# A change to a kernel

A Trainium2 kernel in raw Bass. Each change is traced through the code before it is run; then its result is given, and at the end why.

## The inputs

From the reference program:

~~~python
D_MODEL = 1024
BATCH = 1
SEQ = 256
DEPTH = 1
HEAD_DIM = 64
ROT_DIM = HEAD_DIM // 4
ROPE_THETA = 500000.0
N_HEADS_A = 8
MOBA_BLOCK = 256
MOBA_TOPK = 3
MOBA_CHUNK = 64
DIL_PAIRS = ((128, 1), (512, 4), (2048, 16))
HEADS_PER_GROUP_B = 4
N_HEADS_B = HEADS_PER_GROUP_B * len(DIL_PAIRS)
WIDTH_A = N_HEADS_A * HEAD_DIM
WIDTH_B = N_HEADS_B * HEAD_DIM
WIDTH_B_OUT = HEADS_PER_GROUP_B * HEAD_DIM
IN_COLS = 3 * WIDTH_A + 3 * WIDTH_B + 2 * D_MODEL
N_EXPERTS = 32
TOP_K = 4
D_FF = D_MODEL
SWIGLU_LIMIT = 7.0
SWIGLU_ALPHA = 1.702
EXPERT_BLOCK = 128
NORM_EPS = 1e-5
kernel_name = "moba_dilated_gated_moe_hybrid"
_drawn_inputs = setup_inputs
def setup_inputs(seed: int = 0) -> dict:
    key = jax.random.key(seed)
    ks = jax.random.split(key, 20)
    f32 = jnp.float32
    nrm = lambda k, shape, s: jax.random.normal(k, shape, f32) * s
    L, D, E, F = DEPTH, D_MODEL, N_EXPERTS, D_FF
    return {
        "x": nrm(ks[0], (BATCH, SEQ, D), 1.0),
        "ln_mix_g": 1.0 + nrm(ks[1], (L, D), 0.02),
        "w_in": nrm(ks[2], (L, D, IN_COLS), D ** -0.5),
        "b_gate_a": nrm(ks[3], (L, D), 0.02),
        "b_gate_b": nrm(ks[4], (L, D), 0.02),
        "w_o_a": nrm(ks[5], (L, WIDTH_A, D), WIDTH_A ** -0.5),
        "w_o_b": nrm(ks[6], (L, WIDTH_B_OUT, D), WIDTH_B_OUT ** -0.5),
        "w_out": nrm(ks[7], (L, D, D), D ** -0.5),
        "ln_ffn_g": 1.0 + nrm(ks[8], (L, D), 0.02),
        "w_router": nrm(ks[9], (L, D, E), D ** -0.5),
        "b_router": nrm(ks[10], (L, E), 0.01),
        "w_gate": nrm(ks[11], (L, E, D, F), D ** -0.5),
        "b_gate": nrm(ks[12], (L, E, F), 0.01),
        "w_up": nrm(ks[13], (L, E, D, F), D ** -0.5),
        "b_up": nrm(ks[14], (L, E, F), 0.01),
        "w_down": nrm(ks[15], (L, E, F, D), F ** -0.5),
        "b_down": nrm(ks[16], (L, E, D), 0.01),
        "ln_final_g": 1.0 + nrm(ks[17], (D,), 0.02),
    }
def setup_inputs(seed=0):
    import zlib
    import numpy as np
    out = dict(_drawn_inputs(seed))
    spreads = {}
    factors = {'b_gate_a': 8.0,
     'b_gate_b': 21.472,
     'b_gate': 23.994,
     'b_up': 34.946,
     'b_down': 22.798,
     'ln_final_g': 23.799,
     'ln_mix_g': 2.675,
     'b_router': 3.093}
    for name, (base, spread) in spreads.items():
        noise = np.random.default_rng([zlib.crc32(name.encode()), seed]).standard_normal(out[name].shape)
        drawn = base * np.exp(spread * noise) if base else spread * noise
        out[name] = __import__('jax').numpy.asarray(drawn.astype(out[name].dtype))
    for name, factor in factors.items():
        out[name] = (out[name] * factor).astype(out[name].dtype)
    return out
~~~

## The kernel

This version passes the check below. Parts that the changes do not touch are left out, as marked.

~~~python
from contextlib import ExitStack
import concourse.bass as bass
from concourse import mybir
P = 128
D = 1024
KT = D // P
SEQ = 256
NB = SEQ // P
HD = 64
HEADS_A = 8
HEADS_G = 4
DILATIONS = (1, 4, 16)
# ... lines 13 to 19 left out
EPS = 1e-5
E = 32
TOP_K = 4
SLOTS = 64
MAX_OVER = SEQ * TOP_K // (SLOTS + 1)
# ... lines 25 to 30 left out
FAR = 4096.0
# ... lines 32 to 39 left out
CHUNK = 512
QK_CHUNKS = {0: 0, 1: 4, 3: 8, 4: 12, 5: 16}
V_CHUNKS = {2: (0, 512), 6: (512, 512), 7: (1024, 256)}
GATE_CHUNK0 = 8
# ... lines 44 to 51 stand in the diff
def shape_constants():
    import numpy as np
    c = np.zeros((P, N_CONST), np.float32)
    row, col = np.arange(P)[:, None], np.arange(P)[None, :]
    c[:, C_ID:C_ID + P] = row == col
    c[:, C_TRI:C_TRI + P] = row < col
    c[:, C_ONE:C_ONE + P] = 1.0
# ... lines 59 to 64 stand in the diff
        ang = (np.arange(P) + P * b).astype(np.float32)[:, None] * inv.astype(np.float32)[None, :]
        cos, sin = np.cos(ang).astype(np.float32), np.sin(ang).astype(np.float32)
        c[:, C_COS + b * ROT:C_COS + (b + 1) * ROT] = np.concatenate([cos, cos], 1)
        c[:, C_SIN + b * ROT:C_SIN + (b + 1) * ROT] = np.concatenate([-sin, sin], 1)
    m = np.full((P, N_MASK), HIDE, np.float32)
    for b in range(NB):
        keys = P * (b + 1)
        back = (row + P * b) - np.arange(keys)[None, :]
# ... lines 73 to 78 left out
def layer(nc, x, ln_mix_g, w_in, b_gate_a, b_gate_b, w_o_a, w_o_b, w_out, ln_ffn_g, w_router, b_router,
# ... lines 80 to 83 left out
    def sem(name):
        return ctx.enter_context(nc.semaphore(name))
    with ctx:
        wg_at = nc.sbuf_base + (-nc.sbuf_base) % 32
        wg = sb("wg", [P, KT, D])
        wu = sb("wu", [P, KT, D])
        wd = sb("wd", [P, KT, D])
# ... lines 91 to 98 left out
        xs = sb("xs", [P, NB, D])
# ... lines 100 to 113 left out
        work = sb("work", [P, 4608])
# ... lines 115 to 124 left out
        cst = sb("cst", [P, N_CONST])
# ... lines 126 to 134 left out
        stat = sb("stat", [P, 64])
# ... lines 136 to 138 left out
        y_out, g_fin = ring[0][:, 0:NB, :], ring[8][:, 0, :]
# ... lines 140 to 145 left out
        b_dn = [y_bufs[1][0:E, 512 * h:512 * h + 512] for h in range(2)]
        x_g = o_t[:, 3:5, :].rearrange("p a t -> p (a t)").rearrange("p (k c) -> p k c", c=SLOTS)
        a_t = o_t[:, 0:2, :].rearrange("p a t -> p (a t)").rearrange("p (k c) -> p k c", c=SLOTS)
        sel_t = o_t[:, 2, :]
        sel = work[:, 0:128].rearrange("p (b c) -> p b c", c=SLOTS)
        pick_bias = nc.alloc_sbuf_tensor_at("pick_bias", [P, 2 * SLOTS], F32R, offset=work_at + 128 * 4)
        bias_hi = nc.alloc_sbuf_tensor_at("bias_hi", [P, 2, 512], F32R, offset=gates_at)
        sel_p = work[:, 1536:1792].rearrange("p (b c) -> p b c", c=2 * SLOTS)
        iota_o = work[:, 256:320]
        pick = [work[:, at:at + 128].rearrange("p (k e) -> p k e", e=E) for at in (384, 512)]
        pick_p = work[:, 640:768].rearrange("p (k e) -> p k e", e=E)
        logits = work[:, 768:832].rearrange("p (b e) -> p b e", e=E)
        chosen = work[:, 832:896].rearrange("p (b e) -> p b e", e=E)
        prob = work[:, 896:960].rearrange("p (b e) -> p b e", e=E)
        pos = work[:, 960:1024].rearrange("p (b e) -> p b e", e=E)
        prob_t = work[0:E, 1024:1280]
        tab = work[0:E, 1280:1344]
        offs = work[:, 1344:1360]
        top_v = work[:, 1400:1416]
        top_f = work[:, 1416:1424]
        top_e = work[:, 1424:1432]
        top_i = sb("top_i", [P, NB, 8], U32)
        over_i = sb("over_i", [1, 20], I32)
        ps = ctx.enter_context(nc.psum_tensor("ps", [P, 8, 512], F32))
        G, U, X, DN, Y = 0, 1, 2, 3, 4
        PROJ = ((0, 1), (4, 5))
        MIX = (0, 1, 6, 7)
        ident = cst[:, C_ID:C_ID + P]
# ... lines 174 to 179 stand in the diff
        ld_first = [sem(f"ld_first{q}") for q in range(PARTS)]
        ld_chunk = [sem(f"ld_chunk{s}") for s in range(4)]
        ld_wo, ld_wout, ld_gfin, ld_bdn = sem("ld_wo"), sem("ld_wout"), sem("ld_gfin"), sem("ld_bdn")
        ld_ring = [sem(f"ld_ring{s}") for s in range(RING)]
# ... lines 184 to 190 stand in the diff
        x_turned, h_ready, h_lo_ready = sem("x_turned"), sem("h_ready"), sem("h_lo_ready")
        hi_ready, lo_ready = sem("hi_ready"), sem("lo_ready")
        proj_done, proj_read = sem("proj_done"), sem("proj_read")
        rot_step, rotated = sem("rot_step"), sem("rotated")
# ... lines 195 to 200 left out
        mix_step, mix_ready = sem("mix_step"), sem("mix_ready")
        res_ready = sem("res_ready")
        ld_bias, bias_hi_ready, bias_lo_ready = sem("ld_bias"), sem("bias_hi_ready"), sem("bias_lo_ready")
# ... lines 204 to 214 stand in the diff
        sel_step, g_step, u_step, selp_step = sem("sel_step"), sem("g_step"), sem("u_step"), sem("selp_step")
# ... lines 216 to 222 stand in the diff
        win_v = w_in[0].rearrange("(k p) n -> p k n", p=P)
        row_v = [t[0].rearrange("(k p) -> k p", p=P) for t in (ln_mix_g, b_gate_a, b_gate_b)]
        expert_v = [t[0].rearrange("e (j p r) f -> e j p r f", p=P, r=RUN) for t in (w_gate, w_up, w_down)]
# ... lines 226 to 252 left out
        def _(sp):
            sp.dma_start(xs[:, 0, :], x_v[0]).then_inc(ld_x[0], 16)
            def chunk(c):
                if c >= 4:
                    sp.wait_ge(proj_done, NB * (c - 3))
# ... lines 258 to 260 left out
            def piece(n, e):
                m, j = n % PIECES // 2, n % 2
                sp.dma_start(ring[n % RING][:], expert_v[m][e, j]).then_inc(ld_ring[n % RING], 16)
            sp.dma_start(cst[:], consts).then_inc(ld_cst, 16)
            for q in range(PARTS):
                sp.dma_start(slots[0][:, 2 * q:2 * q + 2, :], win_v[:, 2 * q:2 * q + 2, 0:CHUNK]).then_inc(ld_first[q], 16)
            sp.dma_start(xs[:, 1, :], x_v[1]).then_inc(ld_x[1], 16)
            for c in range(1, 4):
                chunk(c)
            for r in range(1, 3):
                sp.dma_start(rows[8 * r:8 * r + 8, :], row_v[r]).then_inc(ld_rows, 16)
            sp.dma_start(rows_f[:], ln_ffn_g[0].rearrange("(j c) -> j c", c=RUN * P)).then_inc(ld_rows, 16)
            chunk(4)
            sp.dma_start(msk, masks).then_inc(ld_msk, 16)
            for part in range(2):
                for h in range(2):
                    at = 2 * E * part + E * h
                    sp.dma_start(bias_raw[at:at + E, 0, :], b_gate[0][:, 512 * h:512 * h + 512]).then_inc(ld_bias, 16)
                    sp.dma_start(bias_raw[at:at + E, 1, :], b_up[0][:, 512 * h:512 * h + 512]).then_inc(ld_bias, 16)
            sp.dma_start(w_rt[:].rearrange("p (j r) e -> p j r e", r=RUN), w_router[0].rearrange("(j p r) e -> p j r e", p=P, r=RUN))\
              .then_inc(ld_small, 16)
            sp.dma_start(b_rt[:], b_router.broadcast_to([P, E])).then_inc(ld_small, 16)
            for c in range(5, N_CHUNKS):
                chunk(c)
            sp.wait_ge(gate_done, 8)
            sp.dma_start(woa, w_o_a[0].rearrange("(k p) n -> p k n", p=P)).then_inc(ld_wo, 16)
            sp.dma_start(wob, w_o_b[0].rearrange("(k p) n -> p k n", p=P)).then_inc(ld_wo, 16)
            for h in range(2):
                sp.wait_ge(gate_done, 12 + 4 * h)
                sp.dma_start(wo[:, 4 * h:4 * h + 4, :], w_out[0].rearrange("(k p) n -> p k n", p=P)[:, 4 * h:4 * h + 4, :])\
                  .then_inc(ld_wout, 16)
            sp.wait_ge(scored, N_UNITS)
            sp.wait_ge(row_max, n_soft[N_UNITS])
            piece(0, 0)
            sp.wait_ge(pv_done, N_UNITS // 2)
            piece(1, 0)
            sp.wait_ge(oproj_done, KT)
            for n in range(2, 6):
                piece(n, 0)
            sp.wait_ge(mix_ready, KT)
            piece(6, 1)
            for h in range(2):
                sp.wait_ge(wo_used, h + 1)
                piece(7 + h, 1)
            for h in range(2):
                sp.dma_start(b_dn[h], b_down[0][:, 512 * h:512 * h + 512]).then_inc(ld_bdn, 16)
            sp.wait_ge(logit_done, NB)
            piece(9, 1)
            for n in range(RING, E * PIECES):
                sp.wait_ge(pieces_used, n - RING + 1)
                piece(n, n // PIECES)
            sp.wait_ge(pieces_used, E * PIECES - 3)
            sp.dma_start(g_fin, ln_final_g.rearrange("(a d) -> a d", a=1).broadcast_to([P, D])).then_inc(ld_gfin, 16)
            sp.wait_ge(over_ready, 1)
            count = sp.value_load(over_i[0:1, 16:17], min_val=0, max_val=MAX_OVER)
            with sp.If(count > 0):
                with sp.Fori(0, count) as k:
                    e = sp.value_load(over_i[0:1, bass.ds(k, 1)], min_val=0, max_val=E - 1)
                    for q in range(PIECES):
                        sp.wait_ge(pieces_used, (k + E - 1) * PIECES + q + 1)
# ... lines 321 to 327 stand in the diff
        def _(pool):
            pool.memset(stat[:, 60:62], -0.5).then_inc(neg_half, 1)
            pool.wait_ge(neg_half, 1)
            for n in range(3 * NB):
                pool.wait_ge(var_ready, n + 1)
                pool.tensor_tensor(stat[:, 12 + n:13 + n], stat[:, 6 + n:7 + n], stat[:, 60:61], ALU.pow)\
                    .then_inc(rstd_ready, 1)
        @block.scalar
        def _(act):
            act.dma_start(rows[0:8, :], row_v[0]).then_inc(ld_mix, 16)
            def split_hi(c, q):
                n = V_CHUNKS[c][1] if c in V_CHUNKS else CHUNK
                act.activation(w_hi[:, c % 2, 2 * q:2 * q + 2, 0:n], slots[c % 4][:, 2 * q:2 * q + 2, 0:n], ACT.Copy)\
# ... lines 341 to 354 left out
            act.activation(work[:, 1024:2048], xs[:, 1, :], ACT.Square, accum_out=stat[:, 1:2]).then_inc(sq_act, 1)
            split_hi_chunk(1)
            qk_seen = 0
            for c in range(8):
                for b in range(NB):
                    act.wait_ge(proj_done, NB * c + b + 1)
                    if c in QK_CHUNKS:
                        if qk_seen >= 2:
                            act.wait_ge(qk_turned, qk_seen - 1)
                        act.activation(stage[b], ps[:, PROJ[c % 2][b], :], ACT.Copy).then_inc(proj_read, 1)
                        qk_seen += 1
                    else:
                        at, n = V_CHUNKS[c]
                        act.activation(v_tok[:, b, at:at + n], ps[:, PROJ[c % 2][b], 0:n], ACT.Copy).then_inc(proj_read, 1)
# ... lines 369 to 374 left out
            def exps(u):
                for n, (b, at, w, _m) in enumerate(unit_rows(u)):
                    s = n_soft[u] + n
                    act.wait_ge(row_max, s + 1)
                    act.activation(probs[u % 2][:, at:at + w], masked[u % 2][:, at:at + w], ACT.Exp,
                                   bias=stat[:, 20 + (s % 4):21 + (s % 4)], scale=SCALE,
                                   accum_out=stat[:, 24 + (s % 4):25 + (s % 4)]).then_inc(exp_done, 1)
            def evac_o(t):
                act.wait_ge(pv_done, tile_end[t] + 1)
                act.activation(o_t[:, t, :], ps[:, 6 + t % 2, 0:SEQ], ACT.Copy).then_inc(o_ready, 1)
            act.wait_ge(ld_bias, 16 * 8)
            act.activation(bias_hi[2 * E:P], bias_raw[2 * E:P], ACT.Copy).then_inc(bias_hi_ready, 1)
            act.activation(bias_tab[0:2 * E], bias_raw[0:2 * E], ACT.Copy).then_inc(bias_hi_ready, 1)
            act.wait_ge(cols_ready, 2)
            act.wait_ge(bias_lo_ready, 1)
# ... lines 390 to 403 left out
            def split_o(t0, t1):
                act.wait_ge(o_ready, t1)
                act.activation(o_hi[:, t0:t1, :], o_t[:, t0:t1, :], ACT.Copy).then_inc(o_hi_ready, 1)
# ... lines 407 to 409 left out
            split_hi(N_CHUNKS + 1, 1)
            evac_o(5)
            split_o(5, 6)
# ... lines 413 to 418 stand in the diff
                               bias=stat[:, 30 + b:31 + b], accum_out=stat[:, 32 + b:33 + b]).then_inc(rt_exp, 1)
            def item_sigmoid(n):
                act.wait_ge(g_ready, n + 1)
                act.activation(sig, g_act, ACT.Sigmoid, scale=ALPHA).then_inc(sig_done, 1)
            def turned_selection(pairs, bank=DN):
                act.wait_ge(sel_turned, pairs)
                act.activation(sel_t, ps[:, bank, 0:SEQ], ACT.Copy).then_inc(sel_t_ready, 1)
            def gathered_out(n):
                act.wait_ge(gathered, n + 1)
                act.activation(x_rows, ps[:, X, :], ACT.Copy).then_inc(x_rows_ready, 1)
            def turned_activation(n):
                act.wait_ge(a_turned, n + 1)
                act.activation(a_t.rearrange("p (h j) c -> p j h c", h=2),
                               ps[:, G, :].rearrange("p (j h c) -> p j h c", h=2, c=SLOTS), ACT.Copy)\
                   .then_inc(a_t_ready, 1)
            def item_out(n, side, y_pair):
                act.wait_ge(pieces_used, n * PIECES + 6)
                for h in range(2):
                    act.activation(y_pair[SLOTS * side:SLOTS * side + SLOTS, 512 * h:512 * h + 512],
                                   ps[SLOTS * h:SLOTS * h + SLOTS, DN, :], ACT.Copy).then_inc(y_ready, 1)
            def pair(i, first=False, last=False):
                for side in range(2):
# ... lines 441 to 446 left out
                    if last and side:
                        turned_selection(E // 2, bank=X)
# ... lines 449 to 451 left out
            act.wait_ge(prob_turned, 1)
            act.activation(prob_t, ps[0:E, DN, 0:SEQ], ACT.Copy).then_inc(prob_t_ready, 1)
# ... lines 454 to 458 left out
            count = act.value_load(over_i[0:1, 16:17], min_val=0, max_val=MAX_OVER)
            with act.If(count > 0):
                with act.Fori(0, count) as k:
                    n = k + E
                    gathered_out(n)
                    item_sigmoid(n)
# ... lines 465 to 476 stand in the diff
                n = in_ap.shape[0]
                return pe.transpose(out_ap, in_ap, ident[0:n, 0:n])
            pe.wait_ge(ld_cst, 16)
# ... lines 480 to 498 left out
            def lo_by_hi(c, b, bank, n, last=False):
                pe.wait_ge(h_lo_ready, 2 * (b + 1))
                for k in range(KT):
                    mm = pe.matmul(ps[:, bank, 0:n], h_lo[:, b, k, :], w_hi[:, c % 2, k, 0:n],
                                   start=False, stop=(last and k == KT - 1))
# ... lines 504 to 587 left out
            def weigh_values(q):
# ... lines 589 to 592 left out
                for n in range(len(unit_blocks(2 * q))):
                    for u in (2 * q, 2 * q + 1):
                        (b, at, kb, v, first, last) = unit_blocks(u)[n]
                        half = unit_out(u)[1]
                        mm = pe.matmul(ps[HD * half:HD * half + HD, 6 + t % 2, P * b:P * b + P],
                                       v_tok[:, kb, v:v + HD], p_t[u % 2][:, at:at + P], start=first, stop=last,
                                       skip_group_check=True)
# ... lines 600 to 628 left out
            for m in range(KT):
# ... lines 630 to 636 left out
                mixer_product(m, range(4, 6), slice(SEQ, 2 * SEQ)).then_inc(oproj_done, 1)
            pe.wait_ge(ld_wout, 32)
            def out_product(b, h, ks=range(KT)):
                for k in ks:
                    if b == 0 and h == 0:
                        pe.wait_ge(mix_ready, k + 1)
                    mm = pe.matmul(ps[:, 2 + 2 * b + h, :], mix_t[:, k, P * b:P * b + P],
                                   wo[:, k, 512 * h:512 * h + 512], start=(k == 0), stop=(k == KT - 1))
                    if (b, h) == (1, 1) and k % 4 == 3:
                        mm.then_inc(wo_used, 1)
                if k == KT - 1 and (b, h) != (1, 1):
                    mm.then_inc(wout_done, 1)
            def turn_residual(b, h):
                pe.wait_ge(res_ready, 2 * b + h + 1)
                if b == 1:
                    pe.wait_ge(h_ready, 4 + h + 1)
                for k in range(4):
                    mm = turn(ps[:, 6 + h, P * k:P * k + P], every_fourth(xs[:, b, 512 * h:512 * h + 512], k))
                mm.then_inc(x_turned, 1)
            def logits_of(b, ks=range(KT)):
                for k in ks:
                    if k % 4 == 0:
                        pe.wait_ge(h_ready, 4 + 2 * b + k // 4 + 1)
                    mm = pe.matmul(ps[:, b, 0:E], h_t[:, k, P * b:P * b + P], w_rt[:, k, :],
                                   start=(k == 0), stop=(k == KT - 1))
                if k == KT - 1:
                    mm.then_inc(logit_done, 1)
            low, high = range(0, 4), range(4, KT)
            for b in range(NB):
                for h in range(2):
                    out_product(b, h, low)
# ... lines 668 to 701 stand in the diff
                return mm
            def turn_gathered(n):
                pe.wait_ge(x_rows_ready, n + 1)
                turn_rows(X, x_rows).then_inc(xg_turned, 1)
            def turn_activation(n):
                pe.wait_ge(act_ready, n + 1)
                turn_rows(G, a_rows).then_inc(a_turned, 1)
            def product(m, e, bank, lhs, bias=True, again=None):
                if bias:
                    if m == 0:
                        pe.wait_ge(pick_ready, e + 1)
                    pe.matmul(ps[:, bank, :], pick_bias[:], bias_tab[:, m, :], start=True, stop=False, skip_group_check=True)
                    if m == 0:
                        pe.wait_ge(xg_ready, e + 1)
                for j in range(2):
                    n = (E if again is not None else e) * PIECES + 2 * m + j
                    pe.wait_ge(ld_ring[n % RING], (n // RING + 1 if again is None else again + (n // RING + 1)) * 16)
                    for r in range(RUN):
                        k = RUN * j + r
                        for h in range(2):
                            mm = pe.matmul(ps[SLOTS * h:SLOTS * h + SLOTS, bank, :], lhs[:, k, :],
                                           ring[n % RING][:, r, 512 * h:512 * h + 512],
                                           start=(k == 0 and not bias), stop=(k == KT - 1), skip_group_check=True)
                    mm.then_inc(pieces_used, 1)
            def down(n, again=None):
                product(2, n, DN, a_t, bias=False, again=again)
            def turn_selection(pairs, outputs, bank=DN):
                if bank == DN:
# ... lines 730 to 734 left out
            def combine(pairs, slots, y_pair, bs=range(NB)):
                pe.wait_ge(sel_t_ready, pairs)
                for b in bs:
                    for h in range(2):
                        mm = pe.matmul(ps[:, Y + 2 * b + h, :], sel_t[0:slots, P * b:P * b + P],
# ... lines 740 to 746 stand in the diff
            mm.then_inc(prob_turned, 1)
            turn_gathered(0)
            pe.wait_ge(nov_ready, 1)
            pe.wait_ge(prob_t_ready, 1)
            pe.matmul(ps[0:E, DN, 0:1], tri[0:E, 0:E], tab[:, 32:33], start=True, stop=True).then_inc(ostart_done, 1)
            def pair(i, first=False, last=False):
                for side in range(2):
                    n = i * 2 + side
                    product(0, n, G, x_g)
                    if not (last and side):
                        gather(n + 1)
                    if side == 0 and not first:
                        turn_selection(i, i * 4)
                    product(1, n, U, x_g)
                    if side == 0 and first:
                        pe.wait_ge(tab_ready, 1)
                        pe.matmul(ps[:, DN, 0:33], ones[0:E, :], tab[:, 0:33], start=True, stop=True).then_inc(tab_done, 1)
# ... lines 764 to 767 left out
                    if last and side:
                        turn_selection(E // 2, 2 * E, bank=X)
                    turn_activation(n)
                    if side == 0 and first:
                        pe.wait_ge(over_ready, 1)
                    elif side == 1:
                        pe.wait_ge(y_ready, i * 4 + 2)
# ... lines 775 to 785 stand in the diff
            pair(E // 2 - 1, last=True)
            pe.wait_ge(y_ready, 2 * E)
            combine(E // 2, P, y_bufs[(E // 2 - 1) % 2])
            count = pe.value_load(over_i[0:1, 16:17], min_val=0, max_val=MAX_OVER)
            with pe.If(count > 0):
                with pe.Fori(0, count) as k:
                    n = k + E
                    gather(n)
                    turn_gathered(n)
                    product(0, n, G, x_g, again=k)
                    product(1, n, U, x_g, again=k)
# ... lines 797 to 800 left out
                    combine(k + (E // 2 + 1), SLOTS, y_bufs[0])
        @block.vector
        def _(dve):
            def variance(n):
                dve.tensor_scalar(stat[:, 6 + n:7 + n], stat[:, n:n + 1], 1.0 / D, EPS, ALU.mult, ALU.add)\
                   .then_inc(var_ready, 1)
            def normalise(n, b):
                dve.wait_ge(rstd_ready, n + 1)
                dve.tensor_scalar(xn[:, b, :], xs[:, b, :], stat[:, 12 + n:13 + n], None, ALU.mult)\
                   .then_inc(xn_ready, 1)
            dve.wait_ge(ld_x[0], 16)
            dve.tensor_tensor_reduce(work[:, 0:1024], xs[:, 0, :], xs[:, 0, :], 1.0, 0.0, ALU.mult, ALU.add,
                                     stat[:, 0:1]).then_inc(sq_done, 1)
# ... lines 814 to 821 left out
            def input_out(b):
                for h in range(2):
                    dve.wait_ge(x_turned, 2 * b + h + 1)
                    dve.tensor_tensor(h_hi[:, b, 4 * h:4 * h + 4, :],
                                      ps[:, 2 + 2 * b + h, :].rearrange("p (k t) -> p k t", t=P),
                                      spread(cols[:, 4 * h:4 * h + 4], (4, P)), ALU.mult).then_inc(h_ready, 1)
                for h in range(2):
                    dve.wait_ge(h_ready, 2 * b + h + 1)
                    for k in range(4 * h, 4 * h + 4):
                        ins = dve.scalar_tensor_tensor(h_lo[:, b, k, :], ps[:, 2 + 2 * b + h, P * (k % 4):P * (k % 4) + P],
# ... lines 832 to 840 left out
            dve.wait_ge(sq_act, 1)
# ... lines 842 to 858 left out
            for c in range(8):
# ... lines 860 to 866 left out
                if c in QK_CHUNKS:
                    for b in range(NB):
# ... lines 869 to 876 left out
                        dve.tensor_tensor(ra, s[:, :, 0:ROT], cos.broadcast_to([P, 8, ROT]), ALU.mult).then_inc(rot_step, 1)
# ... lines 878 to 883 left out
                        dve.tensor_tensor(s[:, :, 0:ROT], ra, rb, ALU.add).then_inc(rotated, 1)
# ... lines 885 to 890 left out
            def row_maxima(u):
# ... lines 892 to 897 left out
                for n, (b, at, w, mk) in enumerate(unit_rows(u)):
                    s = n_soft[u] + n
                    dve.tensor_tensor_reduce(masked[u % 2][:, at:at + w], flat[:, at:at + w], msk[:, mk:mk + w],
                                             1.0, HIDE, ALU.add, ALU.max, stat[:, 28 + n:29 + n]).then_inc(soft_step, 1)
# ... lines 902 to 907 left out
            def divide(u):
                nonlocal soft_steps
                for n, (b, at, w, _m) in enumerate(unit_rows(u)):
                    s = n_soft[u] + n
                    dve.wait_ge(exp_done, s + 1)
                    dve.reciprocal(stat[:, 34 + (s % 4):35 + (s % 4)], stat[:, 24 + (s % 4):25 + (s % 4)]).then_inc(soft_step, 1)
# ... lines 914 to 916 left out
                    dve.tensor_scalar(pr, pr, stat[:, 34 + (s % 4):35 + (s % 4)], None, ALU.mult).then_inc(probs_ready, 1)
# ... lines 918 to 925 left out
            dve.wait_ge(bias_hi_ready, 1)
            dve.tensor_tensor(bias_tab[2 * E:P], bias_raw[2 * E:P], bias_hi[2 * E:P], ALU.subtract).then_inc(bias_lo_ready, 1)
# ... lines 928 to 944 left out
            for m in range(KT):
                dve.wait_ge(gates_ready, 1 if m < 2 else 2)
                dve.wait_ge(oproj_done, m + 1)
                ta, tb = work[:, 512 * (m % 2):512 * (m % 2) + 256], work[:, 512 * (m % 2) + 256:512 * (m % 2) + 512]
                dve.tensor_tensor(ta, ps[:, MIX[m % 4], 0:SEQ], gates[:, 0, m, :], ALU.mult).then_inc(mix_step, 1)
                dve.tensor_tensor(tb, ps[:, MIX[m % 4], SEQ:2 * SEQ], gates[:, 1, m, :], ALU.mult).then_inc(mix_step, 1)
                dve.wait_ge(mix_step, 2 * m + 2)
                dve.tensor_tensor(mix_t[:, m, :], ta, tb, ALU.add).then_inc(mix_ready, 1)
            dve.wait_ge(mix_ready, KT)
            rt = 0
            def step(ins):
                nonlocal rt
                rt += 1
                ins.then_inc(rt_step, 1)
                dve.wait_ge(rt_step, rt)
            def residual(b, h):
                q = slice(512 * h, 512 * h + 512)
                if (b, h) == (1, 1):
                    dve.wait_ge(wo_used, 2)
                else:
# ... lines 965 to 978 stand in the diff
                                  ps[:, 6 + h, :].rearrange("p (k t) -> p k t", t=P),
                                  spread(cols[:, 24 + 4 * h:24 + 4 * h + 4], (4, P)), ALU.mult).then_inc(h_ready, 1)
            def choose(b):
                dve.wait_ge(logit_done, b + 1)
                dve.wait_ge(rstd_ready, NB + b + 1)
                lg, tv = logits[:, b, :], top_v[:, 8 * b:8 * b + 8]
                step(dve.scalar_tensor_tensor(lg, ps[:, b, 0:E], stat[:, 14 + b:15 + b], b_rt[:], ALU.mult, ALU.add))
                step(dve.max(tv, lg))
                dve.tensor_scalar(stat[:, 30 + b:31 + b], tv[:, 0:1], -1.0, None, ALU.mult).then_inc(rt_exp_in, 1)
                step(dve.max_index(top_i[:, b, :], tv, lg))
                step(dve.tensor_copy(top_f[:, 4 * b:4 * b + 4], top_i[:, b, 0:4]))
                step(dve.tensor_tensor(pick[b], iota[:, 0:E].rearrange("p (a e) -> p a e", a=1).broadcast_to([P, TOP_K, E]),
                                       spread(top_f[:, 4 * b:4 * b + 4], (TOP_K, E)), ALU.is_equal))
                dve.tensor_reduce(chosen[:, b, :], pick[b].rearrange("p k e -> p e k"), AX.X, ALU.add).then_inc(chosen_ready, 1)
            def weigh(b):
                dve.wait_ge(rt_exp, b + 1)
                step(dve.reciprocal(stat[:, 40 + b:41 + b], stat[:, 32 + b:33 + b]))
                step(dve.tensor_scalar(top_e[:, 4 * b:4 * b + 4], top_e[:, 4 * b:4 * b + 4], stat[:, 40 + b:41 + b], None, ALU.mult))
                if b:
# ... lines 998 to 1027 stand in the diff
            def at_expert(tab_ap, e):
# ... lines 1029 to 1035 stand in the diff
                dve.tensor_tensor(half, slot_ids, at_expert(pos, e), ALU.is_equal).then_inc(selp_step, 1)
                dve.wait_ge(selp_step, steps)
                return dve.tensor_tensor(half, half, at_expert(prob, e), ALU.mult)
            def select_pair(i):
# ... lines 1040 to 1042 left out
            def gathered_out(n):
                dve.wait_ge(xg_turned, n + 1)
                dve.tensor_tensor(x_g.rearrange("p (h j) c -> p j h c", h=2),
                                  ps[:, X, :].rearrange("p (j h c) -> p j h c", h=2, c=SLOTS),
                                  gain, ALU.mult).then_inc(xg_ready, 1)
            def gate_part(n):
                dve.wait_ge(pieces_used, n * PIECES + 2)
                dve.tensor_scalar(g_act, ps[:, G, :], LIMIT, None, ALU.min).then_inc(g_ready, 1)
                dve.wait_ge(sig_done, n + 1)
                dve.tensor_tensor(g_act, g_act, sig, ALU.mult).then_inc(g_step, 1)
            def up_part(n):
                dve.wait_ge(pieces_used, n * PIECES + 4)
                dve.tensor_scalar(u_act, ps[:, U, :], LIMIT, -LIMIT, ALU.min, ALU.max).then_inc(u_step, 1)
# ... lines 1056 to 1066 stand in the diff
            dve.tensor_reduce(tab[:, 32:33], tab[:, 33:36], AX.X, ALU.add).then_inc(nov_ready, 1)
            dve.wait_ge(nov_ready, 1)
            gathered_out(0)
            dve.wait_ge(ostart_done, 1)
            step(dve.tensor_scalar(tab[:, 36:52], iota[0:E, 0:16], ps[0:E, DN, 0:1], None, ALU.subtract))
            step(dve.tensor_scalar(tab[:, 0:16], tab[:, 36:52], tab[:, 32:33], None, ALU.is_lt))
            step(dve.tensor_scalar(tab[:, 16:32], tab[:, 36:52], 0.0, None, ALU.is_ge))
            step(dve.tensor_tensor(tab[:, 16:32], tab[:, 0:16], tab[:, 16:32], ALU.mult))
            step(dve.tensor_scalar(tab[:, 36:52], tab[:, 36:52], 1.0, float(SLOTS), ALU.add, ALU.mult))
            step(dve.tensor_tensor(tab[:, 0:16], tab[:, 36:52], tab[:, 16:32], ALU.mult))
            dve.tensor_scalar(tab[:, 16:32], tab[:, 16:32], cst[0:E, C_EID:C_EID + 1], None, ALU.mult).then_inc(tab_ready, 1)
            def overflow_out():
                dve.wait_ge(tab_done, 1)
                step(dve.tensor_copy(offs, ps[:, DN, 0:16]))
                dve.tensor_copy(over_i[0:1, 0:17], ps[0:1, DN, 16:33]).then_inc(over_ready, 1)
            def pair(i, first=False, last=False):
                for side in range(2):
                    n = i * 2 + side
                    if not (last and side):
                        select(n + 1, n + 1)
# ... lines 1087 to 1103 left out
            count = dve.value_load(over_i[0:1, 16:17], min_val=0, max_val=MAX_OVER)
            with dve.If(count > 0):
                with dve.Fori(0, count) as k:
# ... lines 1107 to 1109 left out
                    dve.tensor_tensor(iota_o, iota, offs[:, bass.ds(k, 1)].broadcast_to([P, SLOTS]), ALU.add)\
                       .then_inc(fin_step, 1)
                    dve.wait_ge(fin_step, k + 1)
                    ids = iota_o.rearrange("p (a c) -> p a c", a=1).broadcast_to([P, NB, SLOTS])
                    pick_biases(e)
                    select(n, e, ids)
                    select_p(n + 1, 0, e, ids).then_inc(selp_ready, 1)
# ... lines 1117 to 1139 stand in the diff
    import numpy as _np
    import concourse.bacc as _bacc
    from concourse import mybir as _mybir
    from concourse.bass_utils import run_bass_kernel_spmd as _run
# ... lines 1144 to 1150 left out
    out = nc.dram_tensor("out_dram", (1, SEQ, D), _mybir.dt.float32, kind="ExternalOutput").ap()
# ... lines 1152 to 1154 left out
~~~

## The check

Each version is built for the chip and then run in the instruction-level simulator with its race detector on. The run must end, and the outputs must be finite and agree with the reference within bounds. A version can fail by a data race, a semaphore race, a deadlock, NaN or inf, wrong values, a read of memory that it has not written, or a refusal by the build. The simulator fills memory that was never written with NaN and refuses most reads of bytes that still belong to an earlier tile.

## Change 1, to the kernel above

~~~diff
--- before.py
+++ after.py
@@ -44,8 +44,8 @@
 N_CHUNKS = 12
 CHUNK_COL = [0, 512, 1024, 1536, 2048, 2560, 3072, 3584, 3840, 4352, 4864, 5376]
 QA, KA, QB, KB = 0, 4, 8, 14
-C_ID, C_TRI, C_ONE, C_IOTA, C_EID, C_COS, C_SIN, C_PAIR = 0, 128, 256, 384, 448, 449, 481, 513
-N_CONST = 577
+C_ID, C_TRI, C_ONE, C_IOTA, C_EID, C_COS, C_SIN, C_PAIR, C_FAR, C_IOTF = 0, 128, 256, 384, 448, 449, 481, 513, 577, 705
+N_CONST = 769
 MASK_A = [(0, 128), (128, 256)]
 MASK_B = [(384, 384), (768, 768)]
 N_MASK = 1536
@@ -59,6 +59,8 @@
     c[:, C_IOTA:C_IOTA + 64] = np.arange(64)
     c[:, C_EID] = np.arange(P)
     c[:, C_PAIR:C_PAIR + 64] = row % 64 == np.arange(64)[None, :]
+    c[:, C_FAR:C_FAR + P] = c[:, C_TRI:C_TRI + P] + FAR * c[:, C_ID:C_ID + P]
+    c[:, C_IOTF:C_IOTF + 64] = np.arange(64) + FAR
     half = ROT // 2
     inv = np.float32(500000.0) ** (-np.arange(half, dtype=np.float32) / np.float32(half))
     for b in range(NB):
@@ -174,6 +176,7 @@
         tri = cst[:, C_TRI:C_TRI + P]
         ones = cst[:, C_ONE:C_ONE + P]
         iota = cst[:, C_IOTA:C_IOTA + 64]
+        tri_far, iota_far = cst[:, C_FAR:C_FAR + P], cst[:, C_IOTF:C_IOTF + 64]
         pairs_id = cst[:, C_PAIR:C_PAIR + 64].rearrange("p (h e) -> p h e", e=E)
         ld_x = [sem(f"ld_x{b}") for b in range(NB)]
         ld_mix, ld_cst, ld_msk, ld_rows, ld_small = sem("ld_mix"), sem("ld_cst"), sem("ld_msk"), sem("ld_rows"), sem("ld_small")
@@ -184,7 +187,7 @@
         wo_used = sem("wo_used")
         o_hi_ready, o_lo_ready = sem("o_hi_ready"), sem("o_lo_ready")
         oproj_done, wout_done = sem("oproj_done"), sem("wout_done")
-        sq_act = sem("sq_act")
+        sq_act, sq_res, sq_fin = sem("sq_act"), sem("sq_res"), sem("sq_fin")
         sq_done, var_ready, rstd_ready, xn_ready = sem("sq_done"), sem("var_ready"), sem("rstd_ready"), sem("xn_ready")
         neg_half = sem("neg_half")
         rows_turned, cols_ready = sem("rows_turned"), sem("cols_ready")
@@ -204,11 +207,12 @@
         logit_done, rt_step = sem("logit_done"), sem("rt_step")
         rt_exp_in, rt_exp = sem("rt_exp_in"), sem("rt_exp")
         chosen_ready, prob_ready = sem("chosen_ready"), sem("prob_ready")
-        pos_done, prob_turned, prob_t_ready = sem("pos_done"), sem("prob_turned"), sem("prob_t_ready")
+        pos0_done, pos_done, prob_turned, prob_t_ready = sem("pos0_done"), sem("pos_done"), sem("prob_turned"), sem("prob_t_ready")
         count_done, nov_ready, ostart_done, tab_ready, tab_done, over_ready = (
             sem("count_done"), sem("nov_ready"), sem("ostart_done"), sem("tab_ready"), sem("tab_done"), sem("over_ready"))
         pieces_used = sem("pieces_used")
         pick_ready = sem("pick_ready")
+        first_sel = sem("first_sel")
         sel_ready, gathered, x_rows_ready = sem("sel_ready"), sem("gathered"), sem("x_rows_ready")
         xg_turned, xg_ready = sem("xg_turned"), sem("xg_ready")
         g_ready, sig_done, act_ready = sem("g_ready"), sem("sig_done"), sem("act_ready")
@@ -216,7 +220,7 @@
         a_turned, a_t_ready, y_ready = sem("a_turned"), sem("a_t_ready"), sem("y_ready")
         selp_ready, sel_turned, sel_t_ready = sem("selp_ready"), sem("sel_turned"), sem("sel_t_ready")
         combined = sem("combined")
-        fin_sum = sem("fin_sum")
+        y_gained, fin_act = sem("y_gained"), sem("fin_act")
         fin_step, fin_ready, stored = sem("fin_step"), sem("fin_ready"), sem("stored")
         x_v = x[0].rearrange("(b p) d -> b p d", p=P)
         out_v = out[0].rearrange("(b p) d -> b p d", p=P)
@@ -321,7 +325,10 @@
                         piece(E * PIECES + q, e)
             for b in range(NB):
                 for h in range(2):
-                    sp.wait_ge(fin_ready, 2 * b + h + 1)
+                    if (b, h) == (1, 1):
+                        sp.wait_ge(fin_act, 1)
+                    else:
+                        sp.wait_ge(fin_ready, 2 * b + h + 1)
                     sp.dma_start(out_v[b][:, 512 * h:512 * h + 512], y_out[:, b, 512 * h:512 * h + 512]).then_inc(stored, 16)
             sp.wait_ge(stored, 32 * NB)
         @block.gpsimd
@@ -413,6 +420,13 @@
             act.wait_ge(gate_read, 16)
             for v in (gates[:, :, 0:2, :], gates[:, :, 2:KT, :]):
                 act.activation(v, v, ACT.Sigmoid).then_inc(gates_ready, 1)
+            for n in range(2 * NB):
+                b, h = divmod(n, 2)
+                act.wait_ge(res_ready, n + 1)
+                if n:
+                    act.wait_ge(sq_res, n)
+                act.activation(work[:, 1792:2304], xs[:, b, 512 * h:512 * h + 512], ACT.Square, scale=D ** -0.5,
+                               accum_out=stat[:, 44 + n:45 + n]).then_inc(sq_res, 1)
             for b in range(NB):
                 act.wait_ge(rt_exp_in, b + 1)
                 act.activation(top_e[:, 4 * b:4 * b + 4], top_v[:, 8 * b:8 * b + 4], ACT.Exp,
@@ -465,12 +479,13 @@
                     turned_activation(n)
                     item_out(n, 0, y_bufs[0])
                     turned_selection(k + (E // 2 + 1))
-            for b in range(NB):
-                for h in range(2):
-                    n = 2 * b + h
-                    act.wait_ge(res_ready, 4 + n + 1)
-                    act.activation(work[:, 512 * n:512 * n + 512], xs[:, b, 512 * h:512 * h + 512], ACT.Square,
-                                   accum_out=stat[:, 50 + n:51 + n]).then_inc(sq_act, 1)
+            for n in range(2 * NB):
+                act.wait_ge(combined, (count + E // 2) * 4 - (2 * NB - 1 - n))
+                act.activation(work[:, 512 * n:512 * n + 512], ps[:, Y + n, :], ACT.Square, scale=D ** -0.5,
+                               accum_out=stat[:, 50 + n:51 + n]).then_inc(sq_fin, 1)
+            act.wait_ge(rstd_ready, 3 * NB)
+            act.wait_ge(y_gained, 2 * NB)
+            act.activation(y_out[:, 1, 512:1024], xs[:, 1, 512:1024], ACT.Copy, scale=stat[:, 17:18]).then_inc(fin_act, 1)
         @block.tensor
         def _(pe):
             def turn(out_ap, in_ap):
@@ -668,34 +683,44 @@
             out_product(0, 0, high)
             out_product(0, 1, high)
             out_product(1, 0, high)
-            pe.wait_ge(ld_small, 16 * 2)
-            pe.wait_ge(bias_hi_ready, 2)
-            pe.wait_ge(bias_lo_ready, 1)
             turn_residual(0, 0)
             turn_residual(0, 1)
             out_product(1, 1, range(4, 6))
             turn_residual(1, 0)
+            pe.wait_ge(ld_small, 16 * 2)
+            pe.wait_ge(bias_hi_ready, 2)
+            pe.wait_ge(bias_lo_ready, 1)
+            logits_of(0)
             out_product(1, 1, range(6, KT))
-            logits_of(0, range(0, 4))
+            logits_of(1, range(0, 4))
             turn_residual(1, 1)
-            logits_of(0, range(4, KT))
-            logits_of(1)
             pe.wait_ge(chosen_ready, 1)
-            pe.matmul(ps[:, X, 0:E], tri, chosen[:, 0, :], start=True, stop=True)
-            pe.matmul(ps[:, X, E:2 * E], ones, chosen[:, 0, :], start=True, stop=False)
+            pe.matmul(ps[:, DN, 0:E], tri_far, chosen[:, 0, :], start=True, stop=True).then_inc(pos0_done, 1)
+            logits_of(1, range(4, KT))
+            def gather_block(b):
+                for h in range(2):
+                    mm = pe.matmul(ps[SLOTS * h:SLOTS * h + SLOTS, X, :], sel[:, b, :],
+                                   xs[:, b, 512 * h:512 * h + 512], start=(b == 0), stop=(b == NB - 1),
+                                   skip_group_check=True)
+                if b == NB - 1:
+                    mm.then_inc(gathered, 1)
+            def gather(n):
+                pe.wait_ge(sel_ready, n)
+                for b in range(NB):
+                    gather_block(b)
+            def residual_in(b):
+                for h in range(2):
+                    pe.matmul(ps[:, Y + 2 * b + h, :], ident, xs[:, b, 512 * h:512 * h + 512], start=True, stop=False,
+                              skip_group_check=True)
+            pe.matmul(ps[:, G, E:2 * E], ones, chosen[:, 0, :], start=True, stop=False)
+            pe.wait_ge(first_sel, 1)
+            gather_block(0)
+            residual_in(0)
             pe.wait_ge(chosen_ready, 2)
-            pe.matmul(ps[:, X, E:2 * E], tri, chosen[:, 1, :], start=False, stop=True).then_inc(pos_done, 1)
+            pe.matmul(ps[:, G, E:2 * E], tri_far, chosen[:, 1, :], start=False, stop=True).then_inc(pos_done, 1)
             for b in range(NB):
-                mm = pe.matmul(ps[0:E, G, 0:1], chosen[:, b, :], ones[:, 0:1], start=(b == 0), stop=(b == NB - 1))
+                mm = pe.matmul(ps[0:E, U, 0:1], chosen[:, b, :], ones[:, 0:1], start=(b == 0), stop=(b == NB - 1))
             mm.then_inc(count_done, 1)
-            def gather(n):
-                pe.wait_ge(sel_ready, n + 1)
-                for b in range(NB):
-                    for h in range(2):
-                        mm = pe.matmul(ps[SLOTS * h:SLOTS * h + SLOTS, X, :], sel[:, b, :],
-                                       xs[:, b, 512 * h:512 * h + 512], start=(b == 0), stop=(b == NB - 1),
-                                       skip_group_check=True)
-                mm.then_inc(gathered, 1)
             def turn_rows(bank, rows_ap):
                 for j in range(4):
                     mm = turn(ps[:, bank, P * j:P * j + P], every_fourth(rows_ap, j))
@@ -740,7 +765,8 @@
                                        y_pair[0:slots, 512 * h:512 * h + 512], start=False, stop=False,
                                        skip_group_check=True)
                         mm.then_inc(combined, 1)
-            gather(0)
+            pe.wait_ge(first_sel, 2)
+            gather_block(1)
             pe.wait_ge(prob_ready, 2)
             for b in range(NB):
                 mm = turn(ps[0:E, DN, P * b:P * b + P], prob[:, b, :])
@@ -775,11 +801,12 @@
                     pe.wait_ge(a_t_ready, n + 1)
                     down(n)
                     if side == 0 and first:
+                        residual_in(1)
                         pe.wait_ge(ld_bdn, 32)
                         for b in range(NB):
                             for h in range(2):
                                 pe.matmul(ps[:, Y + 2 * b + h, :], prob_t[:, P * b:P * b + P],
-                                          b_dn[h], start=True, stop=False, skip_group_check=True)
+                                          b_dn[h], start=False, stop=False, skip_group_check=True)
             pair(0, first=True)
             for i in range(1, E // 2 - 1):
                 pair(i)
@@ -965,14 +992,10 @@
                     dve.wait_ge(wout_done, 2 * b + h + 1)
                 dve.tensor_tensor(xs[:, b, q], xs[:, b, q], ps[:, 2 + 2 * b + h, :], ALU.add).then_inc(res_ready, 1)
                 dve.wait_ge(res_ready, 2 * b + h + 1)
-            def squares(b, h):
-                q = slice(512 * h, 512 * h + 512)
-                step(dve.tensor_tensor_reduce(work[:, 1536 + 512 * h:2048 + 512 * h], xs[:, b, q], xs[:, b, q], 1.0, 0.0,
-                                              ALU.mult, ALU.add, stat[:, 44 + 2 * b + h:45 + 2 * b + h]))
             def residual_norm(b):
-                step(dve.tensor_tensor(stat[:, 2 + b:3 + b], stat[:, 44 + 2 * b:45 + 2 * b],
-                                       stat[:, 45 + 2 * b:46 + 2 * b], ALU.add))
-                variance(NB + b)
+                dve.wait_ge(sq_res, 2 * b + 2)
+                dve.tensor_scalar(stat[:, 8 + b:9 + b], stat[:, 44 + 2 * b:45 + 2 * b], stat[:, 45 + 2 * b:46 + 2 * b], EPS,
+                                  ALU.add, ALU.add).then_inc(var_ready, 1)
             def turned_residual(b, h):
                 dve.wait_ge(x_turned, 4 + 2 * b + h + 1)
                 dve.tensor_tensor(h_t[:, 4 * h:4 * h + 4, P * b:P * b + P],
@@ -998,30 +1021,31 @@
                     dve.wait_ge(prob_ready, b)
                 step(dve.tensor_tensor(pick_p, pick[b], spread(top_e[:, 4 * b:4 * b + 4], (TOP_K, E)), ALU.mult))
                 dve.tensor_reduce(prob[:, b, :], pick_p.rearrange("p k e -> p e k"), AX.X, ALU.add).then_inc(prob_ready, 1)
+            def select_first(b, pos_ap):
+                dve.tensor_scalar(sel[:, b, :], iota_far, pos_ap[:, 0:1], stat[:, 14 + b:15 + b], ALU.is_equal, ALU.mult)\
+                   .then_inc(first_sel, 1)
             residual(0, 0)
-            squares(0, 0)
             residual(0, 1)
-            squares(0, 1)
             residual_norm(0)
             residual(1, 0)
             turned_residual(0, 0)
             turned_residual(0, 1)
-            squares(1, 0)
             turned_residual(1, 0)
+            choose(0)
             residual(1, 1)
-            squares(1, 1)
             turned_residual(1, 1)
+            dve.wait_ge(pos0_done, 1)
+            step(dve.tensor_scalar(pos[:, 0, :], ps[:, DN, 0:E], -FAR, None, ALU.add))
+            select_first(0, ps[:, DN, :])
             residual_norm(1)
-            choose(0)
             choose(1)
+            dve.wait_ge(pos_done, 1)
+            select_first(1, ps[:, G, E:2 * E])
+            step(dve.tensor_scalar(pos[:, 1, :], ps[:, G, E:2 * E], -FAR, None, ALU.add))
             def pick_biases(e):
                 dve.tensor_copy(pick_bias[:].rearrange("p (h c) -> p h c", c=SLOTS),
                                 pairs_id[:, :, bass.ds(e, 1)].broadcast_to([P, 2, SLOTS])).then_inc(pick_ready, 1)
-            dve.wait_ge(chosen_ready, 2)
-            step(dve.tensor_scalar(pos, chosen, FAR, -FAR, ALU.mult, ALU.add))
             pick_biases(0)
-            dve.wait_ge(pos_done, 1)
-            step(dve.tensor_tensor(pos, pos, ps[:, X, 0:2 * E].rearrange("p (b e) -> p b e", e=E), ALU.add))
             gain = cols[:, 24:32].rearrange("p (h j a) -> p j h a", h=2, a=1).broadcast_to([P, 4, 2, SLOTS])
             rstd_b = stat[:, 14:16].rearrange("p (b a) -> p b a", a=1).broadcast_to([P, NB, SLOTS])
             iota_b = iota.rearrange("p (a c) -> p a c", a=1).broadcast_to([P, NB, SLOTS])
@@ -1029,7 +1053,7 @@
                 return tab_ap[:, :, bass.ds(e, 1)].broadcast_to([P, NB, SLOTS])
             def select(n, e, slot_ids=iota_b):
                 dve.tensor_tensor(sel, slot_ids, at_expert(pos, e), ALU.is_equal).then_inc(sel_step, 1)
-                dve.wait_ge(sel_step, n + 1)
+                dve.wait_ge(sel_step, n)
                 dve.tensor_tensor(sel, sel, rstd_b, ALU.mult).then_inc(sel_ready, 1)
             def select_p(steps, side, e, slot_ids=iota_b):
                 half = sel_p[:, :, SLOTS * side:SLOTS * side + SLOTS]
@@ -1056,11 +1080,10 @@
                 dve.wait_ge(u_step, n + 1)
                 dve.wait_ge(g_step, n + 1)
                 dve.scalar_tensor_tensor(a_rows, u_act, 1.0, g_act, ALU.add, ALU.mult).then_inc(act_ready, 1)
-            select(0, 0)
             weigh(0)
             weigh(1)
             dve.wait_ge(count_done, 1)
-            cnt = ps[0:E, G, 0:1]
+            cnt = ps[0:E, U, 0:1]
             step(dve.tensor_scalar(tab[:, 33:34], cnt, float(SLOTS), None, ALU.is_gt))
             step(dve.tensor_scalar(tab[:, 34:35], cnt, float(2 * SLOTS), None, ALU.is_gt))
             step(dve.tensor_scalar(tab[:, 35:36], cnt, float(3 * SLOTS), None, ALU.is_gt))
@@ -1117,23 +1140,30 @@
                     gathered_out(n)
                     gate_part(n)
                     up_part(n)
-            for n in range(2 * NB):
+            dve.wait_ge(ld_gfin, 16)
+            def gained(n):
                 b, h = divmod(n, 2)
-                half = xs[:, b, 512 * h:512 * h + 512]
-                dve.wait_ge(combined, (count + E // 2) * 4 - (2 * NB - 1 - n))
-                dve.tensor_tensor(half, half, ps[:, Y + n, :], ALU.add).then_inc(res_ready, 1)
-            dve.wait_ge(ld_gfin, 16)
-            for b in range(NB):
-                dve.wait_ge(sq_act, 1 + 2 * (b + 1))
-                dve.tensor_tensor(stat[:, 4 + b:5 + b], stat[:, 50 + 2 * b:51 + 2 * b], stat[:, 51 + 2 * b:52 + 2 * b], ALU.add)\
-                   .then_inc(fin_sum, 1)
-                dve.wait_ge(fin_sum, b + 1)
-                variance(2 * NB + b)
+                q = slice(512 * h, 512 * h + 512)
+                dve.wait_ge(sq_fin, n + 1)
+                dve.tensor_tensor(xs[:, b, q], ps[:, Y + n, :], g_fin[:, q], ALU.mult).then_inc(y_gained, 1)
+            def final_norm(b):
+                dve.wait_ge(sq_fin, 2 * b + 2)
+                dve.tensor_scalar(stat[:, 10 + b:11 + b], stat[:, 50 + 2 * b:51 + 2 * b], stat[:, 51 + 2 * b:52 + 2 * b], EPS,
+                                  ALU.add, ALU.add).then_inc(var_ready, 1)
+            def scaled(b, h):
+                q = slice(512 * h, 512 * h + 512)
                 dve.wait_ge(rstd_ready, 2 * NB + b + 1)
-                for h in range(2):
-                    q = slice(512 * h, 512 * h + 512)
-                    dve.scalar_tensor_tensor(y_out[:, b, q], xs[:, b, q], stat[:, 16 + b:17 + b], g_fin[:, q], ALU.mult, ALU.mult)\
-                       .then_inc(fin_ready, 1)
+                dve.wait_ge(y_gained, 2 * b + h + 1)
+                dve.tensor_scalar(y_out[:, b, q], xs[:, b, q], stat[:, 16 + b:17 + b], None, ALU.mult).then_inc(fin_ready, 1)
+            gained(0)
+            final_norm(0)
+            gained(1)
+            gained(2)
+            scaled(0, 0)
+            scaled(0, 1)
+            final_norm(1)
+            gained(3)
+            scaled(1, 0)
 _INS = ["x", "ln_mix_g", "w_in", "b_gate_a", "b_gate_b", "w_o_a", "w_o_b", "w_out", "ln_ffn_g", "w_router", "b_router",
         "w_gate", "b_gate", "w_up", "b_up", "w_down", "b_down", "ln_final_g"]
 def kernel(**inputs):
~~~

### Trace

1. Diff, in order.
- Constants: `C_FAR` 577 to 705 and `C_IOTF` 705 to 769, so `N_CONST` is 769. Fill lines and views `tri_far` and `iota_far`.
- Semaphores: `sq_res`, `sq_fin`, `pos0_done`, `first_sel`, `y_gained`, `fin_act` added; `fin_sum` removed.
- SP: the last store waits on `fin_act`.
- ACT: four residual squares into `work[:, 1792:2304]` and `stat` 44 to 47; final squares read PSUM banks 4 to 7; one final scaled copy.
- PE: logits, positions, counts and first gather reordered over banks 0 to 3; `residual_in` seeds banks 4 to 7; `b_dn` products now use `start=False`.
- DVE: `squares` removed, norms rewritten, `select_first` replaces `select(0, 0)`, `select` waits on n, counts read from bank U, tail rewritten.

2. Constants. 577+128=705 and 705+64=769, so nothing overlaps. `C_TRI` and `C_ID` are filled before `C_FAR` is built. `cst` grows by 768 bytes per partition; the total cannot be formed, as many allocations are left out. The old and new row sizes, 2308 and 3076 bytes, both leave 4 modulo 32, so later alignment is not shifted.

3. Residual squares. ACT at n=0 waits `res_ready` 1, and at n=3 waits `res_ready` 4 and `sq_res` 3. Scaling by `D ** -0.5` before Square makes each accumulator a share of the mean. `residual_norm(0)` waits `sq_res` 2 and writes `stat[8]`; Pool at n=2 reads `stat[6+2]` and writes `stat[14]`. For b=1 the columns are 9 and 15. The indices agree.
Does the scratch at 1792 to 2304 clash? The removed DVE squares wrote 1536 to 2560 in this same window. The printed router views end at 1432, and `sel_p` ends at 1792. The last square is awaited by DVE (`sq_res` 4) before `first_sel` 2, hence before any `gathered` that ACT then waits on. No clash in the printed lines.

4. Could the new queue order deadlock? DVE does `residual(0,0)`, `(0,1)`, norm 0, `residual(1,0)`, `turned_residual(0,0)`, `(0,1)`, `(1,0)`, `choose(0)`.
- PE has issued three complete out products (`wout_done` 3) and turns at `x_turned` 5 and 6. `turn_residual(1, 0)` needs `res_ready` 3 and `h_ready` 5, which `turned_residual(0,0)` gives.
- `logits_of(0)` needs `h_ready` 5 and 6, then gives `logit_done` 1.
- `choose(0)` needs that and `rstd_ready` 3, from norm 0.
- PE goes on to `out_product(1, 1, range(6, KT))`, giving `wo_used` 2, without waiting for DVE's choice. `logits_of(1, range(0, 4))` needs `h_ready` 7, from `turned_residual(1,0)`, ahead of `choose(0)`.
- `residual(1,1)` gives `res_ready` 4. `turn_residual(1, 1)` gives `x_turned` 8, and `turned_residual(1,1)` gives `h_ready` 8.
- PE takes `chosen_ready` 1, gives `pos0_done`, finishes logits 1, then waits `first_sel` 1. DVE gives it before norm 1 and `choose(1)`. No edge runs backwards.
ACT's squares end at `res_ready` 4, while its first exponent is only consumed by `weigh(0)`, later. No cycle.

5. PSUM banks in that stretch.
- Bank 3 (DN) takes `tri_far` times `chosen[0]`; its old content was read by `residual(0,1)`, before `chosen_ready` 1.
- Bank 0 (G): `choose(0)` read logits 0 before `chosen_ready` 1.
- Bank 2 (X) was read by `residual(0,0)`.
- Bank 1 (U) takes counts after `chosen_ready` 2, so after `choose(1)` read it.
- Banks 4 and 5 were read by `residual(1,0)` and `(1,1)`, covered by the PE waits on `res_ready` 3 and 4.
Does DVE read G while PE writes it? After `pos_done`, DVE reads bank 0 twice; PE next writes G in `product(0, 0, G, x_g)`, behind `pick_ready` 1, which follows the stepped `pos[:, 1, :]` read. Bank U counts are read in awaited steps before `gathered_out(0)`; its `xg_ready` 1 gates PE's product 0, and U follows that. Bank DN's two reads precede `first_sel` 1. Neither collision nor early overwrite.

6. Accumulation. The Trainium skill's PSUM page says a `first_mm` clears the bank's bits over the written quadrants. In X, `gather_block(0)` starts partitions 0 to 63 and 64 to 127, separate quadrants, and nothing else touches X before `gather_block(1)`. In G, the ones product starts columns 32 to 63 and `tri_far` adds there, with other banks between. Banks 4 to 7 get one start each from `residual_in`; `b_dn` and all `combine` products add. Banks 6 and 7 are seeded in pair 0, after `h_ready` 8 showed the turned residual was read. Result: x plus bias plus experts, once.

7. Position values. A chosen token gets prefix+4096, others prefix alone; subtracting FAR matches the old formula. Block 1 adds block 0's total through ones. `iota_far` equals prefix+4096 for slot=prefix, and an unchosen prefix under 256 cannot match. All are small integers.
`select_first` takes a PSUM pointer scalar and an SBUF one, both [P,1] fp32; the Vector page requires only a shared dtype for two pointers. `stat[14+b]` was awaited in `choose(b)`.

8. Selection counts. `select(1,1)` is now the first: `sel_step` 1, `sel_ready` 1, and `gather(1)` waits 1. At n=17, 17; at n=31, 31; overflow k=0 is n=32, the 32nd. Does `select(1)` overwrite `sel` under the first gather? DVE first passed `gathered_out(0)`, waiting `xg_turned` 1, which follows `x_rows_ready` and `gathered` 1. Ordered.

9. Final squares. With count=0, ACT waits `combined` 61, 62, 63, 64; each of 16 combines gives four increments, in bank order 4 to 7. ACT reads bank 4 as PE moves to 5. DVE's `gained(n)` reads bank 4+n only after `sq_fin` n+1, so ACT has left it.
Is `work[:, 0:2048]` still in use? ACT no longer waits through DVE. But `combine` waits `sel_t_ready`, behind the last selection turn, and PE passed the last activation; matmuls complete in program order, so readers of `sel` and `pick_bias` are done. With overflow, offsets, positions and probabilities are read before that item's `selp_ready`. Transitive order holds for the printed accesses.

10. Tail. `gained(n)` overwrites `xs` after every gather and `residual_in`. `final_norm(b)` writes `stat[10+b]`, Pool n=4+b writes `stat[16+b]`. DVE order: `gained(0)`, norm 0, gained 1 and 2, scaled twice, norm 1, `gained(3)`, `scaled(1,0)`. `scaled(0,0)` needs `y_gained` 1 and rstd 5. ACT waits rstd 6 and `y_gained` 4, scales by `stat[17]`, and writes the last quarter only. SP waits `fin_ready` 1, 2, 3, then `fin_act` 1. Counts agree.
`g_fin` is awaited on `ld_gfin` before its first read. `y_out` is slot 0; the overflow pieces 192 to 197 land in slots 2 to 7 with ten slots. `sq_act` is still awaited at 1 and raised once.

11. `residual_in` operands: `ident` already pairs with `xs` in the turns, `xs` with `work` in gathers, and `cst` with `work` in the position products. The shape [128,128] by [128,512] fills one bank.

12. Forecast: no fault found. The riskiest access is `gained` reading the Y banks beside ACT's squares, closed by `dve.wait_ge(sq_fin, n + 1)`. Remaining doubt lies in left-out aliases of `work` and the total SBUF space.

Verdict before the run: it passes the check (chance of passing: 87 in 100).

### Result

The version passed the check. It also gave the right result on a Trainium2 chip.

## Why change 1 passed

A near version failed with a data race:

~~~text
RaceCondition: Single-core race (core 0)
WRITE(work) without proper synchronization with prior op WRITE(work) which is Activation instruction #127, but this WRITE is only synchronized with Activation instructions through #126.
Prior Instruction I-836 : ACT Activation wait:S[sq_res]>=2 out=[dt.float32@work_set+1024:[[4608, 128], [1, 512]], dt.float32@stat_set+46:[[64, 128], [1, 1]]] in=[dt.float32@xs_set+1024:[[2048, 128], [1, 512]], 0, 0.03125, 0] func=ActivationFunctionType.Square  update:S[sq_res]++1
Current Instruction I-6015 : DVE Max wait:S[rt_step]>=1 out=[dt.float32@work_set+1400:[[4608, 128], [1, 8]]] in=[dt.float32@work_set+768:[[4608, 128], [1, 32]]]  update:S[rt_step]++1
~~~

From that version to this one:

~~~diff
--- before.py
+++ after.py
@@ -426,5 +426,5 @@
                 if n:
                     act.wait_ge(sq_res, n)
-                act.activation(work[:, 1024:1536], xs[:, b, 512 * h:512 * h + 512], ACT.Square, scale=D ** -0.5,
+                act.activation(work[:, 1792:2304], xs[:, b, 512 * h:512 * h + 512], ACT.Square, scale=D ** -0.5,
                                accum_out=stat[:, 44 + n:45 + n]).then_inc(sq_res, 1)
             for b in range(NB):
~~~

The delicate place is the scratch output of the four residual squares on ACT. ACT issues them as `res_ready` advances, while DVE goes on to `choose(0)` without waiting for all of them. `choose(0)` waits `rstd_ready` 3, which rests on `sq_res` 2, so DVE is ordered only behind squares n=0 and n=1.

In the near version the scratch was `work[:, 1024:1536]`. The message pairs I-836, the square that waits `sq_res` 2 and accumulates into `stat` column 46 (n=2), with I-6015, DVE's Max writing `work` at 1400 for 8 columns: `dve.max(tv, lg)`, the first half of `top_v`. Columns 1400 to 1407 lie inside 1024 to 1535, and DVE is synchronized only through Activation #126, one before #127.

In this version the output is `work[:, 1792:2304]`. The router views that `choose` writes end at 1424 (`top_e`, which ACT's exponent writes first, ends at 1432), and `sel_p` is `work[:, 1536:1792]`, so it ends exactly where the scratch begins. Square n=2 may still be in flight under `choose(0)`, but it shares no byte with what `choose(0)` writes; square n=3 waits `res_ready` 4, which `residual(1, 1)` raises only after `choose(0)`. The later wait on `sq_res` 4 in `residual_norm(1)` orders what DVE does after it.

The rule comes from the message: two writes to the same bytes need an order. The disjoint columns come from the code.

The trace in hindsight. The forecast was right. Step 3 decided it: it asked "Does the scratch at 1792 to 2304 clash?" and closed it with the views that "end at 1432" and with `sel_p`, which "ends at 1792". Both numbers recount correctly, as does `sq_res` 4 before `first_sel` 2. Step 12 ranked `gained` beside ACT's squares as the riskiest access; the near run shows that the residual squares' scratch was at least as delicate.

Steps 2, 3, 9 and 10 leaned on left-out lines: the SBUF total, other aliases of `work`, the calls of `combine`, and the ring size. The pass settles the build and, for the run made, the aliases. Whether that run entered the overflow path is not shown.

To carry over. When a reduction moves to another engine and its scratch output shares a buffer with small views, compare the scratch columns with every view that any other engine reads or writes before it waits for the last of those instructions.
